# A change to a kernel

A Trainium2 kernel in Tile. Each change is traced through the code before it is run; then its result is given, and at the end why.

## The inputs

From the reference program:

~~~python
D_MODEL = 1024
BATCH = 1
SEQ = 1024
DEPTH = 1
ROPE_THETA = 10000.0
RMS_EPS = 1e-6
NEG_INF = -1e30
MLA_HEADS = 8
MLA_Q_RANK = 256
MLA_KV_RANK = 128
MLA_NOPE_DIM = 64
MLA_ROPE_DIM = 32
MLA_V_DIM = 64
MLA_QK_DIM = MLA_NOPE_DIM + MLA_ROPE_DIM
MLA_WIDTH = MLA_HEADS * MLA_V_DIM
Q_BLOCK = 128
DIL_CONFIGS = ((128, 1), (512, 4), (2048, 16))
DIL_GROUPS = len(DIL_CONFIGS)
DIL_HEADS_PER_GROUP = 8
DIL_HEAD_DIM = 64
DIL_HEADS = DIL_GROUPS * DIL_HEADS_PER_GROUP
DIL_QKV_WIDTH = DIL_HEADS * DIL_HEAD_DIM
DIL_WIDTH = DIL_HEADS_PER_GROUP * DIL_HEAD_DIM
IN_SPLITS = (MLA_Q_RANK, MLA_KV_RANK, MLA_ROPE_DIM, MLA_WIDTH,
             DIL_QKV_WIDTH, DIL_QKV_WIDTH, DIL_QKV_WIDTH, DIL_WIDTH,
             D_MODEL, D_MODEL)
IN_WIDTH = sum(IN_SPLITS)
kernel_name = "hybrid_mla_dilated_gated_encoder"
_drawn_inputs = setup_inputs
def setup_inputs(seed: int = 0) -> dict:
    key = jax.random.key(seed)
    ks = jax.random.split(key, 14)
    f32 = jnp.float32
    def normal(k, shape, fan_in):
        return jax.random.normal(k, shape, f32) * fan_in ** -0.5
    def gain(k, shape):
        return 1.0 + 0.02 * jax.random.normal(k, shape, f32)
    x = jax.random.normal(ks[0], (BATCH, SEQ, D_MODEL), f32)
    positions = jnp.broadcast_to(jnp.arange(SEQ, dtype=jnp.int32)[None, :], (BATCH, SEQ))
    return {
        "x": x,
        "positions": positions,
        "attn_norm_g": gain(ks[1], (DEPTH, D_MODEL)),
        "w_in": normal(ks[2], (DEPTH, D_MODEL, IN_WIDTH), D_MODEL),
        "b_gate": 0.02 * jax.random.normal(ks[3], (DEPTH, 2 * D_MODEL), f32),
        "mla_q_norm_g": gain(ks[4], (DEPTH, MLA_Q_RANK)),
        "mla_kv_norm_g": gain(ks[5], (DEPTH, MLA_KV_RANK)),
        "w_uq": normal(ks[6], (DEPTH, MLA_Q_RANK, MLA_HEADS * MLA_QK_DIM), MLA_Q_RANK),
        "w_ukv": normal(ks[7], (DEPTH, MLA_KV_RANK, MLA_HEADS * (MLA_NOPE_DIM + MLA_V_DIM)), MLA_KV_RANK),
        "w_o_mla": normal(ks[8], (DEPTH, MLA_WIDTH, D_MODEL), MLA_WIDTH),
        "w_o_dil": normal(ks[9], (DEPTH, DIL_WIDTH, D_MODEL), DIL_WIDTH),
        "w_out": normal(ks[10], (DEPTH, D_MODEL, D_MODEL), D_MODEL),
        "final_norm_g": gain(ks[11], (D_MODEL,)),
    }
def setup_inputs(seed=0):
    import zlib
    import numpy as np
    out = dict(_drawn_inputs(seed))
    spreads = {}
    factors = {'attn_norm_g': 8.0,
     'b_gate': 21.74,
     'mla_q_norm_g': 8.0,
     'mla_kv_norm_g': 8.0,
     'final_norm_g': 8.012}
    for name, (base, spread) in spreads.items():
        noise = np.random.default_rng([zlib.crc32(name.encode()), seed]).standard_normal(out[name].shape)
        drawn = base * np.exp(spread * noise) if base else spread * noise
        out[name] = __import__('jax').numpy.asarray(drawn.astype(out[name].dtype))
    for name, factor in factors.items():
        out[name] = (out[name] * factor).astype(out[name].dtype)
    return out
~~~

## The kernel

This version passes the check below. Parts that the changes do not touch are left out, as marked.

~~~python
from contextlib import ExitStack
import numpy as np
import concourse.bacc as bacc
import concourse.bass as bass
import concourse.tile as tile
from concourse import mybir
from concourse.bass_utils import run_bass_kernel_spmd
F32 = mybir.dt.float32
F32R = mybir.dt.float32r
I32 = mybir.dt.int32
AF = mybir.ActivationFunctionType
ALU = mybir.AluOpType
AX = mybir.AxisListType
PSUM = bass.MemoryType.PSUM
DRAM = bass.MemoryType.DRAM
S = 1024
D = 1024
EPS = 1e-6
NEG = -8e30
MAGIC = 12582912.0
INV_2PI = 0.15915493667125702
C_2PI = (6.28125, 0.0019350051879882812, 3.019915981956753e-07, 2.5579538487363607e-12)
# ... lines 23 to 35 stand in the diff
            next(gen)
        except StopIteration as e:
            return e.value
class Net:
# ... lines 40 to 48 left out
    def dma(self, out, in_):
        out, in_ = (x.bitcast(F32) if x.dtype == F32R else x for x in (out, in_))
        self.nc.sync.dma_start(out=out, in_=in_)
    def mm3(self, out, lh, ll, rh, rl, start, stop, skip=False):
        mm = self.nc.tensor.matmul
        mm(out, lh, rh, start=start, stop=False, skip_group_check=skip)
        mm(out, lh, rl, start=False, stop=False, skip_group_check=skip)
        return mm(out, ll, rh, start=False, stop=stop, skip_group_check=skip)
    def split(self, raw, h, l, sub):
        self.nc.scalar.copy(out=h, in_=raw)
        sub.tensor_tensor(out=l, in0=raw, in1=h.bitcast(F32), op=ALU.subtract)
    def wtile(self, src, wp=None, n=8, bufs=4):
        raw = self.wp.tile([128, 8, 128], F32, name="w_raw")
        wp = wp or self.wp
# ... lines 63 to 71 left out
    def at(self, w, i):
        return tuple(x[:, i % 4] for x in w[i // 4])
    def proj_steps(self, w, half, pool):
        ps = pool.tile([128, 512], F32, name="pj")
        t = slice(half * 512, half * 512 + 512)
        for kc in range(8):
# ... lines 78 to 88 left out
        self.ident, self.ga, self.gq, self.hb, self.iv = c[:, 0:128], c[:, 128:136], c[:, 136:139], c[:, 139:155], c[:64, 155:156]
# ... lines 90 to 96 left out
        for _ in range(3):
# ... lines 98 to 117 left out
    def latent_proj(self, lp, wl, xp, pj):
# ... lines 119 to 125 left out
        for half in range(2):
            ps = [pj.tile([128, 512], F32, name="pj") for _ in range(4)]
            todo = []
            for kc in range(8):
                self.load_x(half, kc, xp)
                if half == 0:
                    raw = wl.tile([128, 416], F32, name="wl_raw", bufs=3)
# ... lines 133 to 159 left out
        pt = pp.tile([128, 512], F32, name="pj")
# ... lines 161 to 191 left out
    def rope(self, pa, pb, cos, sin, tp):
        nc = self.nc
        v = nc.vector
        m = [tp.tile([128, 512], F32, name=f"rope_m{i}") for i in range(4)]
        for mi, (p, tab) in zip(m, ((pa, cos), (pb, sin), (pb, cos), (pa, sin))):
            v.tensor_tensor(out=mi, in0=p, in1=tab, op=ALU.mult)
        nc.gpsimd.tensor_tensor(out=m[0], in0=m[0], in1=m[1], op=ALU.subtract)
        nc.gpsimd.tensor_tensor(out=m[2], in0=m[2], in1=m[3], op=ALU.add)
        return m[0], m[2]
    def up_weights(self, lp):
# ... lines 202 to 206 left out
        for i in range(3):
            raw = lp.tile([128, 1024], F32, name="u_raw")
# ... lines 209 to 212 left out
    def latents(self, up, lp, tp, pj):
# ... lines 214 to 216 left out
        for half in range(2):
            c512 = slice(half * 512, half * 512 + 512)
# ... lines 219 to 234 left out
                pt = pj.tile([128, 512], F32, name="pj")
# ... lines 236 to 241 left out
            cos, sin = self.cos_m[:, c512], self.sin_m[:, c512]
# ... lines 243 to 255 left out
                ps = pj.tile([128, 512], F32, name="pj")
# ... lines 257 to 264 left out
            pa, pb = up_q(slice(512, 640)), up_q(slice(640, 768))
# ... lines 266 to 271 left out
                ps = pj.tile([128, 512], F32, name="pj")
# ... lines 273 to 277 left out
            for t in range(4):
                ps = pj.tile([128, 512], F32, name="pj")
# ... lines 280 to 284 left out
                r0 = half * 512 + t * 128
                self.dma(self.mv[r0:r0 + 128], st.rearrange("p h a d -> p (h a d)"))
    def dil_v(self, g, quad, tp, pj):
        nc, a = self.nc, self.a
        w = []
        for kk in range(2):
            raw = self.wp.tile([128, 4, 256], F32, name="w_raw")
            self.dma(raw, a["wv"][g * 2 + quad, kk])
            for k in range(0, 4, 2):
                wp = (self.wp, self.wpx)[kk]
# ... lines 295 to 298 left out
        for t in range(8):
            ps = pj.tile([128, 512], F32, name="pj")[:, :256]
            for kc in range(8):
                wh, wl = w[kc // 2]
                sl = slice(128 * t, 128 * t + 128)
# ... lines 304 to 306 left out
            if g < 2:
# ... lines 308 to 311 left out
                if g == 0:
                    dst = self.dv[0][128 * t + 64:128 * t + 192, x]
                else:
                    dst = self.dv[1].rearrange("(r m) x -> m r x", r=4)[32 * t:32 * t + 32, :, x]
                self.dma(dst, st.rearrange("p h a d -> p (h a d)"))
            else:
                st = tp.tile([128, 4, 64], F32, name="dv_s2")
                nc.scalar.mul(st, pv, f)
                self.dma(self.dv[2][128 * t:128 * t + 128, quad * 256:quad * 256 + 256], st.rearrange("p h d -> p (h d)"))
    def block_sums(self, sp, tp):
        nc, a = self.nc, self.a
        p = nc.gpsimd
        self.sh = [sp.tile([128, 4, 512], F32R, name=f"s{i}_h") for i in range(4)]
        self.sl = [sp.tile([128, 4, 512], F32R, name=f"s{i}_l") for i in range(4)]
        for kc in range(4):
            y = {}
            for i in range(2):
                for k in range(2):
                    x = y[i, k] = tp.tile([128, 512], F32, name=f"y{i}{k}", bufs=2)
                    c = kc + 4 * k
                    self.dma(x, a["xt"][i, :, c])
                    nc.scalar.mul(x, x, self.ga[:, c:c + 1])
            p.tensor_tensor(out=y[1, 1], in0=y[1, 0], in1=y[1, 1], op=ALU.add)
            p.tensor_tensor(out=y[1, 0], in0=y[0, 0], in1=y[1, 0], op=ALU.subtract)
            p.tensor_tensor(out=y[0, 0], in0=y[1, 1], in1=y[0, 0], op=ALU.subtract)
# ... lines 337 to 449 stand in the diff
        self.dma(z, self.zs[zj][:, c])
        self.nc.vector.tensor_tensor(out=x, in0=x, in1=z, op=ALU.mult)
        self.split(x, br[0][:, j, c], br[1][:, j, c], self.nc.gpsimd)
# ... lines 453 to 466 stand in the diff
                    yield
            while todo:
                while not self.dil_done:
                    yield
# ... lines 471 to 477 stand in the diff
        bp = right("brm", self.brm_pool)
        self.brm = [bp.tile([128, 4, S], F32R, name=f"brm_{c}") for c in "hl"]
        x_tile = lambda: self.ot.tile([128, 512], F32, name="br_x")
        t_tile = lambda: self.ot.tile([128, 512], F32, name="gate")
        todo = [(j, half) for j in range(3) for half in range(2)]
        for dt in range(8):
            if dt % 2 == 0:
                w = self.wtile(a["wod"][dt // 2])
            for half in range(2):
                c = slice(512 * half, 512 * half + 512)
                t, ps = yield from self.o_proj(1, dt, half, w, dt % 2 * 4, range(4), self.brd, t_tile(), pj)
                m1[dt, half] = self.m1_pool.tile([128, 512], F32, name=f"m1_{dt}{half}")
                nc.vector.scalar_tensor_tensor(out=m1[dt, half], in0=t, scalar=1.0, in1=ps, op0=ALU.add, op1=ALU.mult)
                if todo and todo[0][0] < self.mla_done:
                    j, h2 = todo.pop(0)
                    self.piece(self.ma, j, h2, j, self.brm, x_tile(), t_tile())
                yield
        while todo:
            while todo[0][0] >= self.mla_done:
# ... lines 497 to 511 left out
    def o_proj(self, i, dt, half, w, w0, js, br, t, pp, w3=None):
        c = slice(512 * half, 512 * half + 512)
        ps = pp.tile([128, 512], F32, name="pj")
        self.dma(t, self.gt[8 * i + dt][:, c])
        for j in js:
            wh, wl = self.at(w3, dt) if j == 3 and w3 else self.at(w, w0 + j)
# ... lines 518 to 521 left out
    def mla_attention(self, ap, pp):
        nc = self.nc
        v = nc.vector
        for pair in range(4):
# ... lines 526 to 528 left out
            for hh in range(2):
# ... lines 530 to 539 left out
                for u in range(4):
# ... lines 541 to 558 left out
                    for cp in range(4):
                        pt = pp.tile([128, 512], F32, name="pt", bufs=NB_PT)
                        for c2 in range(2):
                            for b2 in range(2):
                                kc = cp * 2 + c2
# ... lines 564 to 567 left out
                        pl = ap.tile([128, 512], F32R, name="pt_l", bufs=2)
                        self.split(pt, ph, pl, v)
                        for c2 in range(2):
                            kc = cp * 2 + c2
# ... lines 572 to 588 left out
        tp = pp.tile([128, 512], F32, name="pt", bufs=NB_PT)
        nc.tensor.transpose(tp[:8, :128], d.rearrange("p h b -> p (h b)"), self.ident)
        ds = ap.tile([128, 512], F32, name="av_t", bufs=2)[:8, :128]
        nc.scalar.copy(out=ds, in_=tp[:8, :128])
        self.dma(self.mr[pair, half].rearrange("h (b t) -> (h b) t", t=128), ds)
        r = ap.tile([128, 512], F32, name="bc", bufs=NB_BC)
        for hh in range(2):
# ... lines 596 to 610 left out
    def av_sum(self, av, out, ap, view=None):
        nc = self.nc
        t = ap.tile([128, 512], F32, name="av_t", bufs=2)[:64]
        nc.scalar.copy(out=t, in_=av[64:128])
# ... lines 615 to 617 left out
        nc.vector.tensor_tensor(out=out, in0=i0, in1=i1, op=ALU.add)
    def soft_block(self, s, mask, p, st, g, hh, b):
        nc = self.nc
        nm, den = st[:, g, 0, hh, b:b + 1], st[:, g, 1, hh, b:b + 1]
        nc.vector.tensor_tensor_reduce(out=p, in0=s, in1=mask, op0=ALU.add, op1=ALU.min, scale=-0.125, scalar=3e38, accum_out=nm)
        nc.scalar.activation(out=p, in_=p, func=AF.Exp, scale=-1.0, bias=nm, accum_out=den)
    def dil_head(self, g, h, hh, st, num, ap, pp):
        nc = self.nc
        mm = nc.tensor.matmul
        out = slice(64 * hh, 64 * hh + 64)
        pad = 128 if g == 0 else 0
        nch = 9 if g == 0 else 8
# ... lines 630 to 638 stand in the diff
            p = ap.tile([128, 512], F32, name="p", bufs=3)
            for i in range(2):
                b = u * 2 + i
                o = slice(256 * i, 256 * i + 256)
                qs = slice(128 * b, 128 * b + 128)
                ks = slice(128 * b, 128 * b + 256) if g == 0 else slice(256 * u, 256 * u + 256)
# ... lines 645 to 647 left out
                self.soft_block(s[:, o], mask, p[:, o], st, g, hh, b)
            self.feed(FEED[2 * g])
            pt = pp.tile([128, 512], F32, name="pt", bufs=NB_PT)
            order = ((0, 0), (1, 0), (0, 1), (1, 1)) if g == 0 else ((0, 0), (0, 1), (1, 0), (1, 1))
            for n, (c, i) in enumerate(order):
                self.anchor = nc.tensor.transpose(pt[:, 128 * n:128 * n + 128], p[:, 256 * i + 128 * c:256 * i + 128 * c + 128], self.ident)
            self.feed(FEED[2 * g + 1])
            if u % 2 == 0:
                av = pp.tile([128, 512], F32, name="av", bufs=NB_AV)
# ... lines 657 to 665 left out
            else:
# ... lines 667 to 670 left out
                for c in range(2):
                    for n, x in enumerate((th, tl)):
# ... lines 673 to 679 left out
    def dil_classes(self, pair, st, num, ap, pp):
# ... lines 681 to 685 left out
        qz = []
        for hh in range(2):
            h = 2 * pair + hh
            q = self.op.tile([128, 8, 2, 64], F32, name="op_b", bufs=2)
# ... lines 690 to 697 stand in the diff
            self.dma(vz[r, :, hh], self.dv[2].rearrange("(j u) x -> j u x", u=16)[:, :, c])
        nm, den = (st[:, 2, i].rearrange("p h b -> p b h") for i in range(2))
        P = []
        for u in range(2):
            s = self.sp.tile([128, 512], F32, name="s_ps", bufs=NB_S)
            s4 = s.rearrange("p (b h m) -> p b h m", b=4, h=2)
            for i in range(4):
                for hh in range(2):
                    self.anchor = mm(s4[:, i, hh], qz[hh][:, 4 * u + i].rearrange("p e m -> p (e m)"), k[:, hh, 4 * u + i], start=True, stop=True)
            b4 = slice(4 * u, 4 * u + 4)
# ... lines 708 to 710 left out
            v.tensor_tensor(out=p4, in0=s4, in1=nm[:, b4].unsqueeze(3).to_broadcast([128, 4, 2, 64]), op=ALU.add)
            nc.scalar.activation(out=p, in_=p, func=AF.Exp, scale=0.125)
            v.tensor_reduce(out=den[:, b4], in_=p4, axis=AX.X, op=ALU.add)
            self.feed(FEED[4])
            P.append(p)
        for u, p in enumerate(P):
# ... lines 717 to 746 left out
    def combine(self, pair, st, nums, ap, dx, pp):
        nc = self.nc
        v = nc.vector
        tp = pp.tile([128, 512], F32, name="pt", bufs=NB_PT)
        nc.tensor.transpose(tp[:96, :128], st.rearrange("p g a h b -> p (g a h b)"), self.ident)
        ts = ap.tile([128, 512], F32, name="av_t", bufs=2)[:96, :128]
        nc.scalar.copy(out=ts, in_=tp[:96, :128])
        self.dma(self.sd[pair].rearrange("g a h (b t) -> (g a h b) t", t=128), ts)
        sn = dx.tile([16, 3, 4, 64], F32, name="c_sn", bufs=1)
        for g in range(3):
            n = DIL[g]
            src = self.sd[pair, g].rearrange("a h t -> (a h t)")
# ... lines 759 to 779 left out
        v.tensor_tensor(out=dd[:, 0], in0=dd[:, 0], in1=dd[:, 1], op=ALU.add)
        v.tensor_tensor(out=dd[:, 0], in0=dd[:, 0], in1=dd[:, 2], op=ALU.add)
# ... lines 782 to 786 left out
        for half in range(2):
            c = slice(512 * half, 512 * half + 512)
# ... lines 789 to 792 left out
                v.tensor_tensor(out=nums[g][:, c], in0=nums[g][:, c], in1=r, op=ALU.mult)
            for g in (1, 2):
                nc.gpsimd.tensor_tensor(out=nums[0][:, c], in0=nums[0][:, c], in1=nums[g][:, c], op=ALU.add)
        self.dma(self.da[pair], nums[0])
# ... lines 797 to 803 stand in the diff
            mh = {}
            ml = mp.tile([128, 8, S], F32R, name="mg_l")
            early = lambda half, dt: (half, dt) in self.early
            pairs = sorted({dt // 2 for half in range(2) for dt in range(8) if not early(half, dt)})
            order = [(half, 2 * p + i) for p in pairs[:-2] for half in range(2) for i in range(2) if not early(half, 2 * p + i)]
            for half in range(2):
                left = [dt for dt in range(8) if (half, dt) not in order]
                a1, a2 = ([dt for dt in left if early(half, dt) == e] for e in (False, True))
                order += [(half, x) for _, x in sorted([((i + .5) / len(y), x) for y in (a1, a2) for i, x in enumerate(y)])]
            done = [[dt for h, dt in order if h == half] for half in range(2)]
            w = {}
            loads = [(kc, slice(512 * ch, 512 * ch + 512)) for ch in range(2) for kc in range(8)]
            for half, dt in order:
                c = slice(512 * half, 512 * half + 512)
                t = mp.tile([128, 512], F32, name="gate", bufs=5)
                if not early(half, dt):
                    if dt // 2 not in w:
                        w[dt // 2] = self.wtile(a["wom"][dt // 2], n=6)
                    t, ps = run_all(self.o_proj(0, dt, half, w[dt // 2], dt % 2 * 3, range(4), self.brm, t, pp, w3))
                else:
                    t, ps = run_all(self.o_proj(0, dt, half, None, 0, [3], self.brm, t, pp, w3))
                v.scalar_tensor_tensor(out=t, in0=t, scalar=1.0, in1=ps, op0=ALU.add, op1=ALU.mult)
                nc.gpsimd.tensor_tensor(out=t, in0=t, in1=self.m1[dt, half], op=ALU.add)
                mh[dt, half] = self.m1_pool.tile([128, 512], F32R, name=f"m1_{dt}{half}")
                self.split(t, mh[dt, half], ml[:, dt, c], v)
                kc, cs = loads.pop(0)
                raw = mp.tile([128, 512], F32, name="wo_raw", bufs=3)
# ... lines 831 to 837 stand in the diff
                for t in range(8):
                    ts = slice(128 * t, 128 * t + 128)
                    x = tp.tile([128, D], F32, name="x_res")
# ... lines 841 to 844 left out
                    for i, (lo, hi) in enumerate(zip(cuts, cuts[1:])):
                        cs = slice(lo, hi)
                        ps = pp.tile([128, 512], F32, name="pj")[:, :hi - lo]
                        for n, kc in enumerate(done[t // 4]):
                            self.mm3(ps, mh[kc, t // 4][:, 128 * (t % 4):128 * (t % 4) + 128], ml[:, kc, ts], oh[:, kc, cs], ol[:, kc, cs], n == 0, n == 7)
                        v.scalar_tensor_tensor(out=x[:, cs], in0=ps, scalar=0.5, in1=x[:, cs], op0=ALU.mult, op1=ALU.add)
                        nc.scalar.activation(out=y[:, cs], in_=x[:, cs], func=AF.Square, accum_out=ss[:, i:i + 1])
                        nc.gpsimd.tensor_tensor(out=x[:, cs], in0=x[:, cs], in1=gf[:, cs], op=ALU.mult)
                        if i == 0:
                            v.tensor_scalar(out=ss[:, 0:1], in0=ss[:, 0:1], scalar1=0.5 / D, scalar2=0.5 * EPS, op0=ALU.mult, op1=ALU.add)
                        else:
                            v.scalar_tensor_tensor(out=ss[:, i:i + 1], in0=ss[:, i:i + 1], scalar=0.5 / D, in1=ss[:, i - 1:i], op0=ALU.mult, op1=ALU.add)
# ... lines 857 to 861 left out
    def run(self):
        tc, nc = self.tc, self.nc
        with ExitStack() as ctx:
            dp = ctx.enter_context(tc.tile_pool(name="dram", bufs=1, space=DRAM))
            dt = lambda name, shape, d=F32: dp.tile(list(shape), d, name=name)
# ... lines 867 to 908 stand in the diff
                        self.dil_v(g, quad, vp, pj)
                    for x in (self.cos_d, self.sin_d):
                        for half in range(2):
                            c = slice(512 * half, 512 * half + 512)
                            nc.gpsimd.tensor_tensor(out=x[:, c], in0=x[:, c], in1=self.R[:, c], op=ALU.mult)
                    z = vp.tile([128, 8, 64], F32, name="zero", bufs=1)
# ... lines 915 to 939 stand in the diff
                    self.mask1 = m[:, 768:1280].rearrange("p (a b) -> p a b", b=256)
                    self.pt0 = [dx.tile([128, 19 * 128], F32R, name=f"pt0_{c}") for c in "hl"]
# ... lines 942 to 948 stand in the diff
                    self.stop = True
# ... lines 950 to 956 stand in the diff
    f = np.ascontiguousarray
    w = np.asarray(inputs["w_in"])[0].reshape(8, 128, 8096)
    ar = np.arange
    def cols(c):
        return f(w[:, :, c].transpose(1, 0, 2))
    tiles = [416 + 128 * i + ar(128) for i in range(4)]
    tiles += [5536 + 128 * i + ar(128) for i in range(4)]
    tiles += [6048 + 128 * i + ar(128) for i in range(16)]
    for g in range(3):
        for quad in range(2):
            for base in (928, 2464):
                for c in range(2):
                    tiles.append(np.concatenate([base + (g * 8 + quad * 4 + j) * 64 + c * 32 + ar(32) for j in range(4)]))
    wv = np.stack([cols(4000 + i * 256 + ar(256)).reshape(128, 2, 4, 256).transpose(1, 0, 2, 3) for i in range(6)])
    uq = np.asarray(inputs["w_uq"])[0].reshape(2, 128, 8, 96).transpose(1, 0, 2, 3)
    uq = np.concatenate([uq[..., s].reshape(128, 2, -1) for s in (slice(0, 64), slice(64, 80), slice(80, 96))], axis=2)
    ukv = np.asarray(inputs["w_ukv"])[0].reshape(128, 8, 2, 64).transpose(0, 2, 1, 3).reshape(128, 1024)
    wo = [np.asarray(inputs[n])[0].reshape(4, 128, 4, 2, 128).transpose(2, 1, 3, 0, 4) for n in ("w_o_mla", "w_o_dil")]
# ... lines 975 to 992 left out
        "wt": np.stack([cols(t) for t in tiles]),
# ... lines 994 to 1016 left out
~~~

## The check

Each version is built for the chip and then run in the instruction-level simulator with its race detector on. The run must end, and the outputs must be finite and agree with the reference within bounds. A version can fail by a data race, a semaphore race, a deadlock, NaN or inf, wrong values, a read of memory that it has not written, or a refusal by the build. The simulator fills memory that was never written with NaN and refuses most reads of bytes that still belong to an earlier tile. Tile gives a tile its slot at its first write; tiles of one tag take their slots in the order in which the code first writes them, while other ready work may be reordered; a deadlock over slots is found when the kernel is built. The race detector takes semaphore waits and drains, with what follows from them, as order. Queue order serves between TensorE's matmuls and transposes, except in the row-tile case below; on another engine it does not order a compute instruction's write after an earlier compute instruction's read, whatever the distance. It also counts as data races, when nothing orders them, two engines on one PSUM bank and 32-partition quadrant, reads included; two matmuls from different row tiles of one tiling mode into one bank and quadrant; and two Pool instructions in which different Q7 cores both read or both write the same 16 partitions, the cores being counted from each operand's start partition. A wait on an engine's compute instruction covers its earlier compute instructions. Most reads of SBUF or PSUM bytes last written under another tensor's name are refused, padding included.

## Change 1, to the kernel above

~~~diff
--- before.py
+++ after.py
@@ -23,13 +23,13 @@
 PI_LO = 3.1415925
 QK_SCALE = float(np.float32(96.0 ** -0.5))
 FIRST_FEED = 19
-FEED = (1.9, 1.35, 1.2, 1.25, 2, 3, 0.7, 0.7)
+FEED = (1.9, 1.35, 1.2, 1.25, 2, 3, 1.1, 1.1)
 NB_BC = 4
 NB_A = 6
 NB_S, NB_PT, NB_PJ, NB_AV = 4, 2, 1, 1
 DIL = (1, 4, 16)
 T_ZM, T_QK = 0, 24
-ZG_PAIRS = ((8, 2), (10, 5), (12, 8), (14, 11))
+LEAD = 5
 def run_all(gen):
     while True:
         try:
@@ -337,113 +337,151 @@
             p.tensor_tensor(out=y[0, 1], in0=y[0, 1], in1=y[0, 0], op=ALU.subtract)
             for i, x in enumerate((y[1, 1], y[0, 0], y[1, 0], y[0, 1])):
                 self.split(x, self.sh[i][:, kc], self.sl[i][:, kc], nc.vector)
-    def block_pair(self, first, tp, pp):
-        nc, a = self.nc, self.a
-        p, v = nc.gpsimd, nc.vector
-        self.pairs += 1
-        raw = []
+    def block_loads(self, n, item):
+        raw = [self.raw_pools[n % 2].tile([128, 8, 128], F32, name="w_raw") for _ in range(2)]
         for i in range(2):
-            raw.append(self.wp.tile([128, 8, 128], F32, name="w_raw") if self.pairs % 3 == 0 else tp.tile([128, 8, 128], F32, name="w_raw", bufs=4))
-            self.dma(raw[i], a["wt"][first + i])
-        b = {(k, i): raw[i][:, 4 * k:4 * k + 4] for k in range(2) for i in range(2)}
-        hx = lambda i, k: tuple(x[:, 4 * k:4 * k + 4, 512 * i:512 * i + 512] for x in (self.hTh, self.hTl))
-        sx = lambda i: (self.sh[i], self.sl[i])
-        ps = {n: pp.tile([128, 512], F32, name=f"st_{n}") for n in "abcd"}
-        def operand(x):
-            wp = (self.wp, self.wpx)[self.turn % 2]
-            self.turn += 1
+            self.dma(raw[i], self.a["wt"][item[0] + i])
+        self.blk[n] = {(k, i): raw[i][:, 4 * k:4 * k + 4] for k in range(2) for i in range(2)}
+    def block_minus(self, j, items):
+        n, k = divmod(j, 7)
+        if n < len(items) and k in (2, 3, 4, 6):
+            b = self.blk[n]
+            out, x, y = {2: ((0, 0), (0, 1), (0, 0)), 3: ((0, 1), (1, 1), (0, 1)), 4: ((0, 0), (1, 1), (0, 0)), 6: ((1, 0), (1, 0), (0, 0))}[k]
+            self.nc.gpsimd.tensor_tensor(out=b[out], in0=b[x], in1=b[y], op=ALU.subtract)
+    def block_operand(self, j, items):
+        n, k = divmod(j, 7)
+        if n < len(items):
+            wp = (self.wp, self.wpx)[j % 2]
             h = wp.tile([128, 4, 128], F32R, name="w_h", bufs=4)
             l = wp.tile([128, 4, 128], F32R, name="w_l", bufs=4)
-            self.split(x, h, l, p)
-            return h, l
-        def product(bank, w, act, start, stop=False):
-            for kc in range(4):
-                self.mm3(ps[bank], w[0][:, kc], w[1][:, kc], act[0][:, kc], act[1][:, kc], start and kc == 0, stop and kc == 3, skip=True)
-        def minus(out, x, y):
-            p.tensor_tensor(out=b[out], in0=x, in1=b[y], op=ALU.subtract)
-        def copied(bank):
-            x = tp.tile([128, 512], F32, name="st_c", bufs=2)
-            nc.scalar.copy(out=x, in_=ps[bank])
-            return x
-        b11, b21, t1, t3, t2, b22, t4 = (0, 0), (1, 0), (0, 0), (0, 1), (0, 0), (1, 1), (1, 0)
-        w1, w2 = operand(b[b11]), operand(b[b21])
-        minus(t1, b[0, 1], b11)
-        minus(t3, b[b22], (0, 1))
-        product("a", w1, hx(0, 0), True)
-        product("b", w2, hx(0, 1), True, True)
-        w1, w2 = operand(b[t1]), operand(b[t3])
-        minus(t2, b[b22], t1)
-        product("c", w1, sx(0), True)
-        u = copied("a")
-        v.tensor_tensor(out=ps["b"], in0=ps["b"], in1=u, op=ALU.add)
-        product("d", w2, sx(2), True)
-        w1, w2 = operand(b[b22]), operand(b[t2])
-        minus(t4, b[b21], t2)
-        u = copied("c")
+            self.split(self.blk[n][((0, 0), (1, 0), (0, 0), (0, 1), (0, 0), (1, 1), (1, 0))[k]], h, l, self.nc.gpsimd)
+            self.opd[j] = h, l
+    def block_product(self, j, ps):
+        k = j % 7
+        hx = lambda i, c: tuple(x[:, 4 * c:4 * c + 4, 512 * i:512 * i + 512] for x in (self.hTh, self.hTl))
+        act = (lambda: hx(0, 0), lambda: hx(0, 1), lambda: self.s[0], lambda: self.s[2], lambda: self.s[1], lambda: self.s[3], lambda: hx(1, 1))[k]()
+        w = self.opd.pop(j)
+        out = ps["abcdacd"[k]]
+        for kc in range(4):
+            self.mm3(out, w[0][:, kc], w[1][:, kc], act[0][:, kc], act[1][:, kc], k < 4 and kc == 0, k in (1, 4, 5, 6) and kc == 3, skip=True)
+    def block_steps(self, n, item, ps, tp):
+        nc = self.nc
+        v, act = nc.vector, nc.scalar
+        a, b, c, d = (ps[x] for x in "abcd")
+        u = [tp.tile([128, 512], F32, name="st_c", bufs=2) for _ in range(3)]
         t = tp.tile([128, 512], F32, name="st_t")
-        v.tensor_tensor(out=t, in0=ps["d"], in1=u, op=ALU.add)
-        product("a", w2, sx(1), False, True)
-        product("c", w1, sx(3), False, True)
-        product("d", operand(b[t4]), hx(1, 1), False, True)
-        u = copied("a")
-        for bank, x in (("a", t), ("c", u), ("d", u)):
-            v.tensor_tensor(out=ps[bank], in0=ps[bank], in1=x, op=ALU.add)
-        return {(0, 0): ps["b"], (1, 0): ps["c"], (0, 1): ps["d"], (1, 1): ps["a"]}
-    def zg_pair(self, first, tp, pp):
-        nc = self.nc
-        out = self.block_pair(T_ZM + first, tp, pp)
-        st = [tp.tile([128, S], F32, name=f"dq_st{c}0") for c in range(2)]
-        for half in range(2):
+        add = lambda x, y: v.tensor_tensor(out=x, in0=x, in1=y, op=ALU.add)
+        steps = {
+            2: [lambda: act.copy(out=u[0], in_=a)],
+            3: [lambda: add(b, u[0])],
+            4: [lambda: act.copy(out=u[1], in_=c)],
+            5: [lambda: v.tensor_tensor(out=t, in0=d, in1=u[1], op=ALU.add)],
+            6: [lambda: act.copy(out=u[2], in_=a), lambda: add(a, t)],
+            7: [lambda: add(c, u[2])],
+            9: [lambda: add(d, u[2])],
+        }
+        _, g, quad, which = item
+        parts = 2 if g < 2 else 1
+        dst = (self.dq if which == 0 else self.dk)[g][quad]
+        off = 64 if (g == 0 and which) else 0
+        st = {}
+        def tiles(half):
             for i in range(2):
-                z = tp.tile([128, 512], F32, name=f"rope_m{i}")
-                self.zg_out(first + i, half, out[i, half], z, st[i][:, 512 * half:512 * half + 512])
-    def zg_out(self, i, half, ps, z, t):
-        nc = self.nc
-        c = slice(512 * half, 512 * half + 512)
-        nc.vector.tensor_tensor(out=z, in0=ps, in1=self.R[:, c], op=ALU.mult)
-        if i < 8:
-            nc.scalar.activation(out=t, in_=z, func=AF.Tanh, scale=0.5)
-            nc.gpsimd.tensor_tensor(out=t, in0=t, in1=z, op=ALU.mult)
-            nc.gpsimd.tensor_tensor(out=t, in0=t, in1=z, op=ALU.add)
-            self.dma(self.zs[i][:, c], t)
-        else:
-            nc.scalar.activation(out=t, in_=z, func=AF.Tanh, scale=0.5, bias=self.hb[:, i - 8:i - 7])
-            self.dma(self.gt[i - 8][:, c], t)
-    def dil_qk(self, g, quad, which, tp, pp):
-        nc, a = self.nc, self.a
-        v = nc.vector
-        parts = 2 if g < 2 else 1
-        st = [[tp.tile([128, S], F32R if g < 2 else F32, name=f"dq_st{c}{p}") for p in range(parts)] for c in range(2)]
-        out = self.block_pair(T_QK + (g * 2 + quad) * 4 + which * 2, tp, pp)
-        for half in range(2):
+                if g < 2:
+                    st[i, half] = tp.tile([128, 2, 512], F32R, name=f"dq_st{i}{half}")
+                else:
+                    st[i, half] = st[i, 0] if half else tp.tile([128, S], F32, name=f"dq_st{i}0")
+        def rope(half, pa, pb):
             c512 = slice(half * 512, half * 512 + 512)
-            pa, pb = o = out[0, half], out[1, half]
             cos, sin = self.cos_d[:, c512], self.sin_d[:, c512]
-            m = [tp.tile([128, 512], F32, name=f"rope_m{i}") for i in range(2)]
-            for x, y in zip(m, (pb, pa)):
-                v.tensor_tensor(out=x, in0=y, in1=sin, op=ALU.mult)
-            for x in o:
-                v.tensor_tensor(out=x, in0=x, in1=cos, op=ALU.mult)
-            for x, y, op in zip(o, m, (ALU.subtract, ALU.add)):
-                v.tensor_tensor(out=x, in0=x, in1=y, op=op)
-            for c in range(2):
+            m = []
+            def sines():
+                for i, x in enumerate((pb, pa)):
+                    m.append(tp.tile([128, 512], F32, name=f"rope_m{i}"))
+                    v.tensor_tensor(out=m[i], in0=x, in1=sin, op=ALU.mult)
+            def cosines():
+                for x in (pa, pb):
+                    v.tensor_tensor(out=x, in0=x, in1=cos, op=ALU.mult)
+            def sums():
+                v.tensor_tensor(out=pa, in0=pa, in1=m[0], op=ALU.subtract)
+                v.tensor_tensor(out=pb, in0=pb, in1=m[1], op=ALU.add)
+            return sines, cosines, sums
+        def views(half, i, x):
+            if g == 0:
+                return x, [st[i, half][:, p] for p in range(2)]
+            if g == 1:
+                return x.rearrange("p (m r) -> p r m", r=4), [st[i, half][:, p].rearrange("p (r m) -> p r m", r=4) for p in range(2)]
+            return x.rearrange("p (m b e) -> p e b m", b=8, e=2), [st[i, half].rearrange("p (e b m) -> p e b m", e=2, b=8)[:, :, :, 32 * half:32 * half + 32]]
+        def high(half, o):
+            tiles(half)
+            for i in range(2):
+                x, y = views(half, i, o[i])
+                for e in ((slice(None),) if g < 2 else (0, 1)):
+                    ix = (slice(None), e) if g == 2 else slice(None)
+                    act.copy(out=y[0][ix], in_=x[ix])
+        def low(half, o):
+            if g < 2:
+                for i in range(2):
+                    x, y = views(half, i, o[i])
+                    v.tensor_tensor(out=y[1], in0=x, in1=y[0].bitcast(F32), op=ALU.subtract)
+        def store(half):
+            if g == 2:
+                if half:
+                    for i in range(2):
+                        self.dma(dst[i, :, 0], st[i, 0])
+                return
+            for i in range(2):
                 if g == 0:
-                    src, dst = o[c], [x[:, c512] for x in st[c]]
-                elif g == 1:
-                    src = o[c].rearrange("p (m r) -> p r m", r=4)
-                    dst = [x.rearrange("p (r m) -> p r m", r=4)[:, :, 128 * half:128 * half + 128] for x in st[c]]
+                    self.dma(dst[i, :, :, off + 512 * half:off + 512 * half + 512], st[i, half])
                 else:
-                    src = o[c].rearrange("p (m b e) -> p e b m", b=8, e=2)
-                    dst = st[c][0].rearrange("p (e b m) -> p e b m", e=2, b=8)[:, :, :, 32 * half:32 * half + 32]
-                    for e in range(2):
-                        nc.scalar.copy(out=dst[:, e], in_=src[:, e])
-                    continue
-                self.split(src, dst[0], dst[1], v)
-        off = 64 if (g == 0 and which) else 0
-        dst = (self.dq if which == 0 else self.dk)[g]
-        for c in range(2):
-            for p in range(parts):
-                self.dma(dst[quad * 4:quad * 4 + 4, p, c, :, off:off + S], st[c][p])
+                    for p in range(2):
+                        self.dma(dst[i, :, p].rearrange("x (r m) -> x r m", r=4)[:, :, 128 * half:128 * half + 128], st[i, half][:, p].rearrange("p (r m) -> p r m", r=4))
+        put = lambda k, f: steps.setdefault(k, []).append(f)
+        r0, r1 = rope(0, b, c), rope(1, d, a)
+        put(7, r0[0])
+        put(8, r0[1])
+        put(8, r0[2])
+        put(9, r1[0])
+        put(10, lambda: high(0, (b, c)))
+        put(10, r1[1])
+        put(11, r1[2])
+        put(11, lambda: low(0, (b, c)))
+        put(12, lambda: high(1, (d, a)))
+        put(12, lambda: store(0))
+        put(12, lambda: low(1, (d, a)))
+        put(13, lambda: store(1))
+        return steps
+    def blocks(self, items, tp, pp):
+        self.blk, self.opd = {}, {}
+        self.raw_pools = (self.wp, tp)
+        self.s = [(h, l) for h, l in zip(self.sh, self.sl)]
+        places = 7 * len(items)
+        steps, ps = {}, {}
+        for n in range(2):
+            self.block_loads(n, items[n])
+        for j in range(LEAD):
+            self.block_minus(j, items)
+            self.block_operand(j, items)
+        self.block_minus(LEAD, items)
+        with self.tc.manual_schedule():
+            for x in range(1, places + 14):
+                n, k = divmod(x - 1, 7)
+                j = x - 1
+                if j < places:
+                    if k == 0:
+                        ps[n] = {c: pp.tile([128, 512], F32, name=f"st_{c}{n % 2}") for c in "abcd"}
+                        steps[n] = self.block_steps(n, items[n], ps[n], tp)
+                    self.block_product(j, ps[n])
+                todo = []
+                for m, y in ((n, k + 1), (n - 1, k + 8)):
+                    if m in steps:
+                        todo += steps[m].pop(y, [])
+                for f in todo:
+                    f()
+                self.block_operand(j + LEAD, items)
+                self.block_minus(j + LEAD + 1, items)
+                if k == 2 and n + 2 < len(items):
+                    self.block_loads(n + 2, items[n + 2])
     def piece(self, src, j, half, zj, br, x, z):
         c = slice(half * 512, half * 512 + 512)
         self.dma(x, src[j][:, c])
@@ -453,14 +491,24 @@
     def fillers(self, pj):
         nc, tc, a = self.nc, self.tc, self.a
         todo = [(j, half) for j in range(4) for half in range(2)]
-        with tc.tile_pool(name="zt", bufs=2, side="right") as tp:
+        with tc.tile_pool(name="zt", reuse_waits="tile", bufs=2, side="right") as tp:
             z_tile = lambda: tp.tile([128, 512], F32, name="zg_z")
             t_tile = lambda: tp.tile([128, 512], F32, name="zg_t")
-            for i in [4, 5, 6, 7, 0, 1, 2, 3, *range(16, 24)]:
+            for i in [4, 5, 6, 7, 0, 1, 2, 3, *range(16, 24), *range(8, 16)]:
                 w = self.wtile(a["wt"][T_ZM + i])
                 for half in range(2):
+                    c = slice(half * 512, half * 512 + 512)
                     ps = yield from self.proj_steps(w, half, pj)
-                    self.zg_out(i, half, ps, z_tile(), t_tile())
+                    z, t = z_tile(), t_tile()
+                    nc.vector.tensor_tensor(out=z, in0=ps, in1=self.R[:, c], op=ALU.mult)
+                    if i < 8:
+                        nc.scalar.activation(out=t, in_=z, func=AF.Tanh, scale=0.5)
+                        nc.gpsimd.tensor_tensor(out=t, in0=t, in1=z, op=ALU.mult)
+                        nc.gpsimd.tensor_tensor(out=t, in0=t, in1=z, op=ALU.add)
+                        self.dma(self.zs[i][:, c], t)
+                    else:
+                        nc.scalar.activation(out=t, in_=z, func=AF.Tanh, scale=0.5, bias=self.hb[:, i - 8:i - 7])
+                        self.dma(self.gt[i - 8][:, c], t)
                     if self.dil_done and todo:
                         j, h2 = todo.pop(0)
                         self.piece(self.da, j, h2, 4 + j, self.brd, z_tile(), t_tile())
@@ -471,7 +519,7 @@
                 j, h2 = todo.pop(0)
                 self.piece(self.da, j, h2, 4 + j, self.brd, z_tile(), t_tile())
         self.ht_pool.close()
-        right = lambda name, stack, bufs=1: stack.enter_context(tc.tile_pool(name=name, bufs=bufs, side="right"))
+        right = lambda name, stack, bufs=1: stack.enter_context(tc.tile_pool(name=name, reuse_waits="tile", bufs=bufs, side="right"))
         self.m1_pool = right("m1", self.end_pools)
         m1 = self.m1 = {}
         self.ot = right("ot", self.end_pools, 2)
@@ -630,9 +678,11 @@
         q = self.op.tile([128, 2, S], F32R, name="op_b", bufs=2)
         k = self.op.tile([128, S + 128], F32R, name="op_a", bufs=2)
         vv = self.op.tile([128, 9, 128], F32R, name="op_c", bufs=2)
+        hr = slice(32 * (h % 4), 32 * (h % 4) + 32)
         for rows in (slice(0, 64), slice(64, 128)):
-            self.dma(q[rows], self.dq[g][h].rearrange("p c r t -> (c r) p t"))
-        self.dma(k[:, :S + pad], self.dk[g][h].rearrange("a c r t -> (a c r) t"))
+            self.dma(q[rows], self.dq[g][h // 4][:, hr])
+        for p in range(2):
+            self.dma(k[64 * p:64 * p + 64, :S + pad], self.dk[g][h // 4][:, hr, p])
         self.dma(vv[:, :nch], self.dv[g].rearrange("(c p) x -> p c x", p=128)[:, :, 128 * h:128 * h + 128])
         for u in range(4):
             s = self.sp.tile([128, 512], F32, name="s_ps", bufs=NB_S)
@@ -690,8 +740,11 @@
             for e in range(2):
                 r, c = slice(64 * e, 64 * e + 64), slice(512 * e, 512 * e + 512)
                 nc.gpsimd.memset(q[r, :, 1 - e], 0.0)
-                self.dma(q[r, :, e], self.dq[2][h, 0].rearrange("c r t -> (c r) t")[:, c].rearrange("r (b m) -> r b m", b=8))
-                self.dma(k[r, hh], self.dk[2][h, 0].rearrange("c r t -> (c r) t")[:, c].rearrange("r (b m) -> r b m", b=8))
+                hr = slice(32 * (h % 4), 32 * (h % 4) + 32)
+                for i in range(2):
+                    ri = slice(64 * e + 32 * i, 64 * e + 32 * i + 32)
+                    self.dma(q[ri, :, e], self.dq[2][h // 4, i, hr, 0, c].rearrange("r (b m) -> r b m", b=8))
+                    self.dma(k[ri, hh], self.dk[2][h // 4, i, hr, 0, c].rearrange("r (b m) -> r b m", b=8))
             qz.append(q)
             r, c = slice(64 * hh, 64 * hh + 64), slice(128 * pair + 64 * hh, 128 * pair + 64 * hh + 64)
             nc.gpsimd.memset(vz[r, :, 1 - hh], 0.0)
@@ -797,7 +850,7 @@
     def output(self, pp):
         nc, a, tc = self.nc, self.a, self.tc
         v = nc.vector
-        with tc.tile_pool(name="w3", bufs=1) as w3p, tc.tile_pool(name="wo", bufs=1) as wp, tc.tile_pool(name="mg", bufs=1) as mp:
+        with tc.tile_pool(name="w3", reuse_waits="tile", bufs=1) as w3p, tc.tile_pool(name="wo", reuse_waits="tile", bufs=1) as wp, tc.tile_pool(name="mg", reuse_waits="tile", bufs=1) as mp:
             w3 = self.wtile(a["wom3"], wp=w3p, bufs=2)
             oh = wp.tile([128, 8, D], F32R, name="wout_h")
             ol = wp.tile([128, 8, D], F32R, name="wout_l")
@@ -831,7 +884,7 @@
                 self.dma(raw, a["w_out"][128 * kc:128 * kc + 128, cs])
                 self.split(raw, oh[:, kc, cs], ol[:, kc, cs], v)
             self.brm_pool.close()
-            with tc.tile_pool(name="fin", bufs=2) as tp:
+            with tc.tile_pool(name="fin", reuse_waits="tile", bufs=2) as tp:
                 gf = tp.tile([128, D], F32, name="g_fin", bufs=1)
                 self.dma(gf, a["g_final"].partition_broadcast(128))
                 nc.gpsimd.tensor_scalar(out=gf, in0=gf, scalar1=-1.0, scalar2=None, op0=ALU.mult)
@@ -867,42 +920,41 @@
             self.qn, self.kn = dt("s_qn", (512, 2, S), F32R), dt("s_kn", (512, 2, S), F32R)
             self.qr, self.kp = dt("s_qr", (2, 128, 2, S), F32R), dt("s_kp", (32, 2, S), F32R)
             self.mv = dt("s_mv", (S, 1024), F32R)
-            self.dq = [dt(f"s_dq{g}", (8, 2 if g < 2 else 1, 2, 32, S), F32R if g < 2 else F32) for g in range(3)]
-            self.dk = [dt(f"s_dk{g}", (8, 2 if g < 2 else 1, 2, 32, S + (128 if g == 0 else 0)), F32R if g < 2 else F32) for g in range(3)]
+            self.dq = [dt(f"s_dq{g}", (2, 2, 128, 2 if g < 2 else 1, S), F32R if g < 2 else F32) for g in range(3)]
+            self.dk = [dt(f"s_dk{g}", (2, 2, 128, 2 if g < 2 else 1, S + (128 if g == 0 else 0)), F32R if g < 2 else F32) for g in range(3)]
             self.dv = [dt("s_dv0", (S + 128, 1024), F32R), dt("s_dv1", (S, 1024), F32R), dt("s_dv2", (S, 512))]
             self.zs, self.gt = dt("s_zs", (8, 128, S)), dt("s_gt", (16, 128, S))
             self.ma, self.da = dt("s_ma", (4, 128, S)), dt("s_da", (4, 128, S))
             self.mr, self.sd, self.rr = dt("s_mr", (4, 2, 2, 512)), dt("s_sd", (4, 3, 2, 2, S)), dt("s_rr", (4, 6, S))
-            cp = ctx.enter_context(tc.tile_pool(name="const", bufs=1))
+            cp = ctx.enter_context(tc.tile_pool(name="const", reuse_waits="tile", bufs=1))
             self.constants(cp)
             self.rs, self.cst = dt("s_rs", (8, 128)), dt("s_cs", (64, 2, S))
             self.rcol = cp.tile([128, 8], F32, name="rcol")
             self.ht_pool = ExitStack()
             self.end_pools = ExitStack()
             self.brm_pool = ExitStack()
-            self.wp = ctx.enter_context(tc.tile_pool(name="wp", bufs=2, side="right"))
-            hp = self.ht_pool.enter_context(tc.tile_pool(name="ht", bufs=1, side="right"))
+            self.wp = ctx.enter_context(tc.tile_pool(name="wp", reuse_waits="tile", bufs=2, side="right"))
+            hp = self.ht_pool.enter_context(tc.tile_pool(name="ht", reuse_waits="tile", bufs=1, side="right"))
             self.R = hp.tile([128, S], F32, name="R")
             self.hTh = hp.tile([128, 8, S], F32R, name="hT_h")
             self.hTl = hp.tile([128, 8, S], F32R, name="hT_l")
-            self.turn = self.pairs = 0
-            with tc.tile_pool(name="wpx", bufs=2, side="right") as self.wpx, tc.tile_pool(name="cosd", bufs=1, side="right") as dpool, ExitStack() as sums:
-                with tc.tile_pool(name="pj_a", bufs=NB_A, space=PSUM) as pj, tc.tile_pool(name="dvp", bufs=3, side="right") as vp:
-                    with tc.tile_pool(name="lp", bufs=1) as lp, tc.tile_pool(name="pj_l", bufs=8 - NB_A, space=PSUM) as pl:
-                        with tc.tile_pool(name="wl", bufs=1) as wl, tc.tile_pool(name="xp", bufs=3) as xp:
+            with tc.tile_pool(name="wpx", reuse_waits="tile", bufs=2, side="right") as self.wpx, tc.tile_pool(name="cosd", reuse_waits="tile", bufs=1, side="right") as dpool, ExitStack() as sums:
+                with tc.tile_pool(name="pj_a", reuse_waits="tile", bufs=NB_A, space=PSUM) as pj, tc.tile_pool(name="dvp", reuse_waits="tile", bufs=3, side="right") as vp:
+                    with tc.tile_pool(name="lp", reuse_waits="tile", bufs=1) as lp, tc.tile_pool(name="pj_l", reuse_waits="tile", bufs=8 - NB_A, space=PSUM) as pl:
+                        with tc.tile_pool(name="wl", reuse_waits="tile", bufs=1) as wl, tc.tile_pool(name="xp", reuse_waits="tile", bufs=3) as xp:
                             self.latent_proj(lp, wl, xp, pj)
                             self.tables(xp)
                             self.token_factors(xp, pl)
-                        with tc.tile_pool(name="cosm", bufs=1) as mpool, tc.tile_pool(name="up", bufs=1) as lp:
+                        with tc.tile_pool(name="cosm", reuse_waits="tile", bufs=1) as mpool, tc.tile_pool(name="up", reuse_waits="tile", bufs=1) as lp:
                             self.cos_m, self.sin_m = self.table(mpool, "cs_m", 32)
                             self.cos_d, self.sin_d = self.table(dpool, "cs_d", 0)
                             up = self.up_weights(lp)
-                            with tc.tile_pool(name="lt", bufs=2) as tp:
+                            with tc.tile_pool(name="lt", reuse_waits="tile", bufs=2) as tp:
                                 self.latents(up, lp, tp, pl)
                             self.dil_v(0, 0, vp, pj)
                             self.dil_v(0, 1, vp, pj)
-                    sp = sums.enter_context(tc.tile_pool(name="sums", bufs=1))
-                    with tc.tile_pool(name="bs", bufs=1) as tp:
+                    sp = sums.enter_context(tc.tile_pool(name="sums", reuse_waits="tile", bufs=1))
+                    with tc.tile_pool(name="bs", reuse_waits="tile", bufs=1) as tp:
                         self.block_sums(sp, tp)
                         self.dil_v(1, 0, vp, pj)
                     for g, quad in ((1, 1), (2, 0), (2, 1)):
@@ -915,25 +967,19 @@
                     nc.gpsimd.memset(z, 0.0)
                     for r in (0, S + 64):
                         self.dma(self.dv[0][r:r + 64].rearrange("r (a b) -> (r a) b", b=512), z.rearrange("p a b -> p (a b)"))
-                        self.dma(self.dk[0][:, :, :, :, r:r + 64].rearrange("h a c r t -> (a c r) h t"), z)
-                with tc.tile_pool(name="dt", bufs=1, side="right") as tp, tc.tile_pool(name="st", bufs=2, space=PSUM) as pp:
-                    zg, n = list(ZG_PAIRS), 0
-                    for quad in range(2):
-                        for g in range(3):
-                            for which in range(2):
-                                self.dil_qk(g, quad, which, tp, pp)
-                                n += 1
-                                if zg and zg[0][1] == n:
-                                    self.zg_pair(zg.pop(0)[0], tp, pp)
+                        for p in range(2):
+                            self.dma(self.dk[0][:, :, :, p, r:r + 64].rearrange("q c x t -> x (q c) t"), z[:, 0:4])
+                with tc.tile_pool(name="dt", reuse_waits="tile", bufs=1, side="right") as tp, tc.tile_pool(name="st", reuse_waits="tile", bufs=1, space=PSUM) as pp:
+                    self.blocks([(T_QK + (g * 2 + quad) * 4 + which * 2, g, quad, which) for quad in range(2) for g in range(3) for which in range(2)], tp, pp)
             at = ExitStack()
-            pp = ctx.enter_context(tc.tile_pool(name="at", bufs=1, space=PSUM))
-            pj = at.enter_context(tc.tile_pool(name="pj_b", bufs=NB_PJ, space=PSUM))
+            pp = ctx.enter_context(tc.tile_pool(name="at", reuse_waits="tile", bufs=1, space=PSUM))
+            pj = at.enter_context(tc.tile_pool(name="pj_b", reuse_waits="tile", bufs=NB_PJ, space=PSUM))
             self.dil_done, self.mla_done, self.brm, self.early, self.stop = False, 0, None, [], False
             self.fill = self.fillers(pj)
             for _ in range(FIRST_FEED):
                 next(self.fill)
-            with tc.tile_pool(name="op", bufs=1) as self.op, tc.tile_pool(name="ap", bufs=1) as ap:
-                with tc.tile_pool(name="dx", bufs=1) as dx, tc.tile_pool(name="at_s", bufs=1, space=PSUM) as self.sp:
+            with tc.tile_pool(name="op", reuse_waits="tile", bufs=1) as self.op, tc.tile_pool(name="ap", reuse_waits="tile", bufs=1) as ap:
+                with tc.tile_pool(name="dx", reuse_waits="tile", bufs=1) as dx, tc.tile_pool(name="at_s", reuse_waits="tile", bufs=1, space=PSUM) as self.sp:
                     m = dx.tile([128, 1280], F32, name="masks")
                     self.dma(m, self.a["masks"])
                     self.mask0 = m[:, 0:768].rearrange("p (a b) -> p a b", b=256)
@@ -942,7 +988,7 @@
                     for x in self.pt0:
                         nc.gpsimd.memset(x.bitcast(F32).rearrange("p (s q) -> p s q", q=128)[:, 0:19:9], 0.0)
                     self.dil_attention(ap, dx, pp)
-                with tc.tile_pool(name="brd", bufs=1) as bp, tc.tile_pool(name="at_s2", bufs=2, space=PSUM) as self.sp2:
+                with tc.tile_pool(name="brd", reuse_waits="tile", bufs=1) as bp, tc.tile_pool(name="at_s2", reuse_waits="tile", bufs=2, space=PSUM) as self.sp2:
                     self.brd = [bp.tile([128, 4, S], F32R, name=f"brd_{c}") for c in "hl"]
                     self.dil_done = True
                     self.mla_attention(ap, pp)
@@ -950,7 +996,7 @@
                     for _ in self.fill:
                         pass
             at.close()
-            with tc.tile_pool(name="yo", bufs=5, space=PSUM) as py:
+            with tc.tile_pool(name="yo", reuse_waits="tile", bufs=5, space=PSUM) as py:
                 self.output(py)
             self.end_pools.close()
 def _layout(inputs):
~~~

### Trace

Step 1. The hunks, in order.
- Constants: `FEED` changes its last two numbers, `ZG_PAIRS` goes, `LEAD = 5` comes.
- `block_pair`, `zg_pair`, `zg_out` and `dil_qk` go. `block_loads`, `block_minus`, `block_operand`, `block_product`, `block_steps` and `blocks` come, with tags `w_raw`, `w_h`, `w_l`, `st_c`, `st_t`, `rope_m0/1`, `dq_st{i}{half}` and PSUM tags `st_a0` to `st_d1`.
- `fillers`: the index list gains `range(8, 16)` and the body of `zg_out` moves inline.
- `dil_head`, `dil_classes`: reads follow a new layout of `dq`/`dk`.
- `run`: `dq`/`dk` shapes, the zero stores, pool `dt` with `bufs=1`, PSUM pool `st` with `bufs=1`, one call to `blocks`.
- Pools gain `reuse_waits="tile"`.

Step 2. Products. Is the seven-product scheme kept? Operand keys by k are (0,0), (1,0), (0,0), (0,1), (0,0), (1,1), (1,0). They stand for b11, b21, t1, t3, t2, b22, t4. Activations are hx(0,0), hx(0,1), s0, s2, s1, s3, hx(1,1), and banks are `"abcdacd"`. The old calls were a/b11, b/b21, c/t1, d/t3, a/t2, c/b22, d/t4 with the same activations. The start flag `k < 4 and kc == 0` hits each bank's first product only. The second products to a, c and d accumulate on their set bits. The match is exact.

Step 3. In-place differences. Prologue: operand 0, operand 1, minus 2 writes (0,0)=(0,1)-(0,0), operand 2, minus 3 writes (0,1)=(1,1)-(0,1), operand 3, minus 4 writes (0,0)=(1,1)-(0,0), operand 4. At x=1 come operand 5, then minus 6, (1,0)=(1,0)-(0,0). Operand 1 has already read (1,0), and (0,0) holds t2. The values are t1, t3, t2, t4 as before.

Step 4. Bank arithmetic. `u[0]` copies a at place 2, before product 4 writes a at place 5. `u[1]` copies c at place 4, before place 6. `t` reads d at place 5, before place 7. At place 6 `u[2]` copies a before `add(a, t)`. `add(c, u[2])` at 7 follows product 5, and `add(d, u[2])` at 9 follows product 6. `rope(0, b, c)` and `rope(1, d, a)` are the old `out` pairs. For half 0: sines at 7, after the add to c; sums at 8; high at 10; low at 11. For half 1: sines at 9, sums at 11, high and low at 12. The arithmetic closes.

Step 5. PSUM. Eight tags at one buffer make eight banks, and `pj_a` and `pj_l` have closed by then. Item n+2 takes `st_a0` at place 15 of item n, whose last read is at place 12. The last trip is x=97, and item 11 finishes at x=77+13=90. No leftover step remains.

Step 6. Small SBUF tags. `st_c` has two slots: u0 (2 to 3), u1 (4 to 5), u2 (6 to 9), next u0 (9 to 10), next u1 (11 to 12). Never more than two are live. `st_t`, `rope_m*` and `dq_st*` have one slot each, and each lifetime ends before the next item's first write seven places later. `w_h` has four slots in `wp` and four in `wpx`, against at most six operands ahead. These hold.

Step 7. Raw weights. The new line is `raw = [self.raw_pools[n % 2].tile([128, 8, 128], F32, name="w_raw") for _ in range(2)]`, with `self.raw_pools = (self.wp, tp)`. How many slots does each pool give the tag?
- n=0: `self.wp` was opened with `bufs=2`. Two tiles, two slots.
- n=1: `tp` is `tc.tile_pool(name="dt", reuse_waits="tile", bufs=1, side="right")`. The call carries no `bufs=`, so tag `w_raw` has one slot here. The removed line carried `bufs=4` for exactly this pool.

The prologue runs `for n in range(2): self.block_loads(n, items[n])`. For n=1 the DMA into raw[0] takes the only slot. The DMA into raw[1] is the first write of the second tile and needs a slot of the same tag. That slot frees only after every access to raw[0].

Step 8. Can raw[0] of item 1 be finished without raw[1]? `self.blk[n]` maps (k, i) to raw[i], so (0,0) and (1,0) are raw[0] while (0,1) and (1,1) are raw[1]. `block_minus` at k=2 computes (0,0) from (0,1) and (0,0). It writes raw[0] and reads raw[1], so it must follow raw[1]'s DMA. The operands for k=2, 4 and 6 read raw[0] after that. Thus raw[0]'s release waits for a read of raw[1], raw[1]'s DMA waits for raw[0]'s release, and the cycle is closed.

Could something free the slot early? `self.blk[1]` is used at places 7 to 13, all written after both DMAs, and no other tile joins. Could the two tiles carry different tags? Both are named `w_raw`, and the passing code relies on the name as tag: `name="pj"` is allocated four times from a pool of `NB_A`, and `wl_raw` carries its own `bufs=3`. Reordering cannot help, since the dependency is on data. The same happens at n=3, 5, 7, 9 and 11.

Step 9. Remaining places: the new layout. Writer: `dst[i, :, :, off + 512 * half:...]` is [128, 2, 512], equal to the staging tile. For g=1, `dst[i, :, p]` splits as r=4, m=256 and takes 128 columns per half, matching [128, 4, 128]. For g=2 the whole [128, 1024] goes once, after half 1. Row j*32+r of c=i is what `hr` picks with h % 4. The zero stores cover columns 0 to 63 and 1088 to 1151 for both parts, through `z[:, 0:4]` against (q c)=4.

Step 10. `self.dma(q[rows], self.dq[g][h // 4][:, hr])` pairs [64, 2, 1024] with [2, 32, 2, 1024], 131072 elements each, in the same order c, r, p, t. The `k` read pairs [64, 1152] with [2, 32, 1152]. The Trainium skill does not say whether the builder takes differing shapes of equal count. The source collapses to few strides, and `dil_classes` splits by `i`. That leans towards acceptance.

Step 11. Fillers. Indices 8 to 15 now write gt 0 to 7, which `zg_pair` wrote before; indices 16 to 23 write gt 8 to 15. All 24 tiles are covered once, so `o_proj` finds every gate.

Step 12. Weighing. The arithmetic, banks and layout hold on paper. The one certain fault is the pair of `w_raw` tiles in a one-slot tag of pool `dt`. It is met on every schedule while slots are assigned, before any simulation. The doubt over DMA shapes is smaller and would show as a refusal. The forecast is that the build will find a deadlock over the `w_raw` slot at item 1's second load.

Verdict before the run: it deadlocks (chance of passing: 4 in 100).

### Result

The version deadlocked.

~~~text
DeadlockException: Deadlock detected!
Tile w_raw_2632 (needed by I-2634, InstDMACopy from kernel.py::51) is waiting for a slot of tag 'w_raw' (without tag= or offset=, a tile's tag is its name) of pool 'dt' (bufs=1); all of that tag's slots are held by w_raw_2631.
If the tiles on a line above must be live at the same time, raise bufs= for their tag or give some of them another tag.
  line 1061, in kernel: r = run_bass_kernel_spmd(program(arrays), [arrays], core_ids=[0])
  line 1056, in program: with tile.TileContext(nc, schedule_with_timeline_sim=True) as tc:
~~~

## Trying a fix

Steps 7 and 8 found this fault: `w_raw_2631` is `raw[0]` of item 1 and `w_raw_2632` is its `raw[1]`, in pool `dt` with `bufs=1`. A repair can give that tag two slots in `tp`; the count in `block_loads` covers every odd item and repeats the count that `self.wp` already has.

~~~diff
--- before.py
+++ after.py
@@ -339,5 +339,5 @@
                 self.split(x, self.sh[i][:, kc], self.sl[i][:, kc], nc.vector)
     def block_loads(self, n, item):
-        raw = [self.raw_pools[n % 2].tile([128, 8, 128], F32, name="w_raw") for _ in range(2)]
+        raw = [self.raw_pools[n % 2].tile([128, 8, 128], F32, name="w_raw", bufs=2) for _ in range(2)]
         for i in range(2):
             self.dma(raw[i], self.a["wt"][item[0] + i])
~~~

Both loads of item 1 then find a slot. Item 3 loads after operand 13, the last read of item 1's pair. The tag takes 8 KiB per partition in `dt`, against 16 KiB in the passing version, so space should hold. The exception names the `TileContext` line, which suggests that the DMA shapes of step 10 were accepted while the code was traced. What remains is a race or a further slot cycle under the manual schedule, or in the longer fillers. Chance of passing: 84 in 100.

The patched version passed the check.

The run confirms that two slots for `w_raw` in `dt` let the build, the simulator and the race detector finish; the patched version was not run on a chip. The patch cures the fault and adds no order; beyond slot space it gives up nothing of the change. The check asked for no other edit. That the held tile belongs to item 1 is an inference, since the message names no item.

## Why change 1 failed

The rule that decides the case comes from the message: without `tag=` or `offset=` a tile's tag is its name, and tiles that must be live together need as many slots of that tag. A call without its own `bufs=` takes the pool's count.

Before the change, the removed `block_pair` asked for `bufs=4` on the `w_raw` tiles it drew from `tp`, while those from `self.wp` had that pool's `bufs=2`. The change merged both calls into one and dropped the count.

On a chip. The build stops while the instructions are being ordered, so no program exists and nothing reaches a chip.

The trace in hindsight. The forecast was right, decided by steps 7 and 8.

The numbers in step 8's "`self.blk[1]` is used at places 7 to 13" are operand indices, not trips, nor the places within an item that steps 4 to 6 count. With `block_operand(j + LEAD, items)` and LEAD 5, the trips are x=3 to x=9. Both DMAs still precede them in the code, so the finding stands.

The doubt of step 10, DMA operands of unlike shape but equal count, is settled for the build and the simulator by the patched version, which passed with those reads unaltered.

To carry over. When a tile() call loses its own `bufs=`, as here where one call draws from a choice of pools, count the tiles of that tag live together against the default `bufs` of each pool, and look for a use of an earlier tile that must wait for a later one.
